# A change to a kernel

A Trainium2 kernel in Tile. Each change is traced through the code before it is run; then its result is given, and at the end why.

## The inputs

From the reference program:

~~~python
D_MODEL = 2048
BATCH = 1
SEQ = 512
DEPTH = 1
CHUNK = 64
N_META = 16
HEAD_DIM = 128
D_ATTN = D_MODEL // 2
ATTN_HEADS = D_ATTN // HEAD_DIM
POOL_WINDOWS = (2, 4, 8, 16)
N_POOL_GROUPS = len(POOL_WINDOWS)
D_POOL = D_MODEL // 2
POOL_GROUP_DIM = D_POOL // N_POOL_GROUPS
D_FF = 11 * D_MODEL // 4
CONV_WIDTH = 3
Q_BLOCK = 128
EPS = 1e-6
SPLIT_SIZES = (D_ATTN, D_ATTN, D_ATTN, ATTN_HEADS, D_POOL, D_MODEL, D_MODEL)
SPLIT_IDX = tuple(int(i) for i in np.cumsum(SPLIT_SIZES)[:-1])
D_IN = sum(SPLIT_SIZES)
F_OFF = 3 * D_ATTN
kernel_name = 'hybrid_fox_pool_convffn'
_drawn_inputs = setup_inputs
def setup_inputs(seed: int = 0) -> dict:
    key = jax.random.key(seed)
    ks = jax.random.split(key, 18)
    f32 = jnp.float32
    nrm = lambda k, shape, s: jax.random.normal(k, shape, f32) * s
    gain = lambda k, n: jnp.ones((DEPTH, n), f32) + nrm(k, (DEPTH, n), 0.02)
    b_in = nrm(ks[4], (DEPTH, D_IN), 0.02)
    f_bias = jax.random.uniform(ks[5], (DEPTH, ATTN_HEADS), f32, 1.0, 5.0)
    b_in = b_in.at[:, F_OFF:F_OFF + ATTN_HEADS].add(f_bias)
    return {
        'x': nrm(ks[0], (BATCH, SEQ, D_MODEL), 1.0),
        'meta_tokens': nrm(ks[1], (N_META, D_MODEL), 1.0),
        'mix_pre_g': gain(ks[2], D_MODEL),
        'w_in': nrm(ks[3], (DEPTH, D_MODEL, D_IN), D_MODEL ** -0.5),
        'b_in': b_in,
        'w_attn_o': nrm(ks[6], (DEPTH, D_ATTN, D_MODEL), D_ATTN ** -0.5),
        'pool_w': nrm(ks[7], (DEPTH, N_POOL_GROUPS, POOL_GROUP_DIM, POOL_GROUP_DIM), POOL_GROUP_DIM ** -0.5),
        'pool_scale': jnp.ones((DEPTH, D_POOL), f32) + nrm(ks[8], (DEPTH, D_POOL), 0.1),
        'w_pool_o': nrm(ks[9], (DEPTH, D_POOL, D_MODEL), D_POOL ** -0.5),
        'w_out': nrm(ks[10], (DEPTH, D_MODEL, D_MODEL), D_MODEL ** -0.5),
        'mix_post_g': gain(ks[11], D_MODEL),
        'ffn_pre_g': gain(ks[12], D_MODEL),
        'w_ffn_up': nrm(ks[13], (DEPTH, D_MODEL, 2 * D_FF), D_MODEL ** -0.5),
        'ffn_conv_w': nrm(ks[14], (DEPTH, CONV_WIDTH, 2 * D_FF), CONV_WIDTH ** -0.5),
        'ffn_conv_b': nrm(ks[15], (DEPTH, 2 * D_FF), 0.02),
        'w_ffn_down': nrm(ks[16], (DEPTH, D_FF, D_MODEL), D_FF ** -0.5),
        'ffn_post_g': gain(ks[17], D_MODEL),
    }
def setup_inputs(seed=0):
    import zlib
    import numpy as np
    out = dict(_drawn_inputs(seed))
    spreads = {}
    factors = {'mix_pre_g': 2.981,
     'mix_post_g': 3.519,
     'ffn_pre_g': 3.493,
     'ffn_conv_b': 3.475,
     'ffn_post_g': 4.884}
    for name, (base, spread) in spreads.items():
        noise = np.random.default_rng([zlib.crc32(name.encode()), seed]).standard_normal(out[name].shape)
        drawn = base * np.exp(spread * noise) if base else spread * noise
        out[name] = __import__('jax').numpy.asarray(drawn.astype(out[name].dtype))
    for name, factor in factors.items():
        out[name] = (out[name] * factor).astype(out[name].dtype)
    return out
~~~

## The kernel

This version passes the check below.

~~~python
from contextlib import ExitStack
import concourse.bass as bass
import concourse.tile as tile
from concourse import mybir
from concourse._compat import with_exitstack
F32 = mybir.dt.float32
F32R = mybir.dt.float32r
AF = mybir.ActivationFunctionType
OP = mybir.AluOpType
AX = mybir.AxisListType
PSUM = bass.MemoryType.PSUM
DRAM = bass.MemoryType.DRAM
RAW, HI, LO = 6, 4, 4
LOOK = 3
NOUT = 6
P = 128
D = 2048
KT = D // P
META = 16
SEQ = 512
L = META + SEQ
T0 = META - 2
NT = L - T0
NA = 258
NB = 256
HB = T0 + NA
H2 = L - NA
XN = L // 2
HK = KT // 2
H = 8
DFF = 5632
FT = DFF // P
GRP = 4
NG = FT // GRP
EPS = 1e-6
NF = 64
NEG = -1e30
SCALE = P ** -0.5
C_BIN = 0
C_G = [64, 80, 96, 112]
C_W = 128
C_B = C_W + 3 * 88
C_PS = C_B + 88
C_BF = C_PS + 8
C_N = C_BF + 1
def f32(ap):
    return ap.bitcast(F32)
@with_exitstack
def block(ctx, tc, xT, win, wf, wao, wpw, wpo, wout, wup, wdn, consts, out):
    nc = tc.nc
    ctx.enter_context(tc.manual_schedule())
    act, dve, pool, pe = nc.scalar, nc.vector, nc.gpsimd, nc.tensor
    cp = ctx.enter_context(tc.tile_pool(name="const", bufs=1))
    fp = ctx.enter_context(tc.tile_pool(name="act", bufs=NF))
    wp = ctx.enter_context(tc.tile_pool(name="wts", bufs=2))
    sp = ctx.enter_context(tc.tile_pool(name="small", bufs=4))
    psum = ctx.enter_context(ExitStack())
    dp = ctx.enter_context(tc.tile_pool(name="dram", bufs=1, space=DRAM))
    def F(name, dt=F32, n=L):
        return fp.tile([P, n], dt, name=name, tag="F")
    banks = []
    def psum_banks(name, single):
        psum.close()
        banks[:] = psum.enter_context(tc.tile_pool(name=name, bufs=8, space=PSUM)), single
    def mm_ps(name):
        return banks[0].tile([P, 1024], F32, name=name, tag="mm", bufs=3)
    def s_ps(name):
        return banks[0].tile([P, 512], F32, name=name, tag="s", bufs=banks[1])
    psum_banks("psum", 8)
    cs = cp.tile([P, C_N], F32, name="cs")
    def col(i, n=1):
        return cs[:, i:i + n]
    order = []
    NC = 4
    qkv = [t for h in range(H) for t in (h, 8 + h, 16 + h)]
    xpairs = list(zip(qkv[NC::2], qkv[NC + 1::2]))
    gates = [(32 + i, 33 + i) for i in range(0, 32, 2)]
    for i in range(4):
        xpairs += [(24 + 2 * i, 25 + 2 * i)] + gates[4 * i:4 * i + 4]
    order += [("in", m) for m in qkv[:NC]]
    order += [("pair", ("in", a), ("in", b)) for a, b in xpairs]
    order += [("pw",)] + [("po", j) for j in range(8)] + [("ao", j) for j in range(8)]
    out_steps = [(i, (0, 1)) for i in range(2, NOUT)] + [(i, (0,)) for i in (0, 1)]
    out_steps += [(i, (0,)) for i in range(NOUT, KT)] + [(i, (1,)) for i in (0, 1, *range(NOUT, KT))]
    order += [("out", i) for i, _ in out_steps]
    NH = 6
    KE, KX = 5, 5
    ups = lambda f0, f1: [("up", s * FT + f) for f in range(f0, f1) for s in (0, 1)]
    order += ups(0, NH) * 2
    order += [("pair", ("up", f), ("up", FT + f)) for f in range(NH, FT)]
    order += [("dn", g, m) for g in range(NG) for m in range(4)]
    srcs = {
        "in": lambda m: win[m], "ao": lambda c: wao[c], "pw": lambda: wpw, "po": lambda c: wpo[c],
        "out": lambda m: wout[m], "up": lambda m: wup[m], "dn": lambda g, m: wdn[g, m],
    }
    loads, units, base = [], [], []
    for key in order:
        base.append(len(units))
        if key[0] == "pair":
            at0 = len(loads)
            for src in key[1:]:
                loads += [(srcs[src[0]](src[1]), c) for c in (0, 1024)]
            units += [(i, at0) for i in ("11", "12", "S2", "S1", "S3", "S4", "22")]
        else:
            for c in (0, 1024):
                units.append(("", len(loads)))
                loads.append((srcs[key[0]](*key[1:]), c))
    raws, sources, ready, sums = {}, {}, {}, {}
    at = {"load": 0, "sum": 0, "hi": 0, "lo": 0, "use": 0, "live": 0}
    NU = len(units)
    NL = len(loads)
    def load_next():
        n = at["load"]
        if n < NL:
            src, c = loads[n]
            raw = wp.tile([P, 1024], F32, name="wraw", tag="wraw", bufs=RAW)
            nc.sync.dma_start(raw, src[:, c:c + 1024])
            raws[n] = raw
            at["load"] += 1
            at["live"] += 1
    def raw_of(n):
        while at["load"] <= n:
            load_next()
        return raws.get(n)
    def drop(n):
        del raws[n]
        at["live"] -= 1
    def load_ahead():
        while at["load"] < NL and at["live"] < RAW:
            load_next()
    def make_source():
        i = at["sum"]
        kind, n = units[i]
        if kind == "":
            sources[i] = raw_of(n)
        else:
            a11, a12, a21, a22 = (raw_of(n + j) for j in range(4))
            if kind == "S2":
                for name in ("S1", "S2"):
                    sums[name] = wp.tile([P, 1024], F32, name="wsum", tag="wsum", bufs=2)
                dve.tensor_tensor(sums["S1"], a21, a22, op=OP.add)
                dve.tensor_tensor(sums["S2"], sums["S1"], a11, op=OP.subtract)
            elif kind == "S3":
                dve.tensor_tensor(a21, a11, a21, op=OP.subtract)
                drop(n)
            elif kind == "S4":
                dve.tensor_tensor(a12, a12, sums["S2"], op=OP.subtract)
            sources[i] = {"11": a11, "12": a12, "S3": a21, "S4": a12, "22": a22}.get(kind) or sums[kind]
        at["sum"] += 1
    def make_hi():
        i = at["hi"]
        while at["sum"] <= i:
            make_source()
        ready[i] = [wp.tile([P, 1024], F32R, name="whi", tag="whi", bufs=HI)]
        act.copy(ready[i][0], sources[i])
        at["hi"] += 1
    def make_lo():
        i = at["lo"]
        while at["hi"] <= i:
            make_hi()
        lo = wp.tile([P, 1024], F32R, name="wlo", tag="wlo", bufs=LO)
        dve.tensor_tensor(lo, sources.pop(i), f32(ready[i][0]), op=OP.subtract)
        ready[i].append(lo)
        kind, n = units[i]
        last = {"": 0, "S3": 2, "S4": 1, "22": 3}.get(kind)
        if last is not None:
            drop(n + last)
        at["lo"] += 1
    def prepare(n, ahead=1, ahead2=None):
        n = min(n, NU - 8)
        while at["lo"] < n:
            make_lo()
            for step, d, make in (("sum", 2 * ahead if ahead2 is None else ahead2, make_source), ("hi", ahead, make_hi)):
                if at[step] < min(at["lo"] + d, NU - 8):
                    make()
    def weights(*key, ahead=1):
        n = at["use"]
        assert order[n] == key, (order[n], key)
        at["use"] += 1
        u = base[n]
        prepare(u + (LOOK if ahead else 1), ahead)
        if ahead:
            load_ahead()
        def w(t):
            if t >= 8 and ahead:
                prepare(u + 1 + LOOK)
                load_ahead()
            c = P * (t % 8)
            hi, lo = ready[u + t // 8]
            return hi[:, c:c + P], lo[:, c:c + P]
        return w
    def pair_weights(*key):
        n = at["use"]
        assert order[n] == ("pair", *key), (order[n], key)
        at["use"] += 1
        u = base[n]
        def unit(i):
            prepare(u + i + 1 + LOOK, 0, 1)
            load_ahead()
            hi, lo = ready[u + i]
            return lambda k: (hi[:, P * k:P * (k + 1)], lo[:, P * k:P * (k + 1)])
        return unit
    def last_weights(i):
        at["quarter"] = at.get("quarter", 2 * NL - 16)
        while at["quarter"] < min(2 * NL, 2 * NL - 16 + i + 5):
            q = at["quarter"]
            raw = raw_of(q // 2)[:, 512 * (q % 2):512 * (q % 2 + 1)]
            hi, lo = F("dh", F32R, 512), F("dl", F32R, 512)
            split(raw, hi, lo)
            last_w.append((hi, lo))
            at["quarter"] += 1
            if q % 2:
                drop(q // 2)
            load_ahead()
        return last_w[i]
    last_w = []
    class Side:
        def __init__(self):
            self.gens, self.wait = [], 0.0
        def add(self, gen):
            self.gens.append(gen)
        def tick(self, us):
            if self.gens:
                self.wait -= us
            while self.gens and self.wait <= 0:
                try:
                    self.wait += next(self.gens[0])
                except StopIteration:
                    self.gens.pop(0)
        def finish(self):
            while self.gens:
                self.wait = 0.0
                self.tick(0.0)
    side, side2 = Side(), Side()
    def split(src, hi, lo):
        act.copy(hi, src)
        dve.tensor_tensor(lo, src, f32(hi), op=OP.subtract)
    def mm3(parts, nk, w, x, more=False):
        us = sum(3 * (xs.stop - xs.start) / 2330.0 for _, xs in parts)
        for k in range(nk):
            wh, wl = w(k)
            xh, xl = x(k)
            for j, (a, b) in enumerate(((wh, xh), (wh, xl), (wl, xh))):
                for po, xs in parts:
                    pe.matmul(po, a, b[:, xs], start=k == 0 and j == 0 and not more,
                              stop=k == nk - 1 and j == 2, skip_group_check=more)
            side.tick(us)
            side2.tick(us)
    ones = cp.tile([P, P], F32, name="ones")
    pool.memset(ones, 1.0)
    ident = cp.tile([P, P], F32, name="ident")
    pool.affine_select(ident, ones, [[1, P]], OP.is_equal, 0.0, base=0, channel_multiplier=-1)
    def rstd_from(accs, dst, n):
        a, s = F("rs_a", n=n), F("rs_s", n=n)
        m = n // 2 if n > 512 else n
        for c in (slice(i, i + m) for i in range(0, n, m)):
            ps = s_ps("ps_rs")[:, :m]
            for j, t in enumerate(accs):
                pe.matmul(ps, ones, t[:, c], start=j == 0, stop=j == len(accs) - 1)
            dve.tensor_scalar(a[:, c], ps, 1.0 / D, EPS, op0=OP.mult, op1=OP.add)
        act.activation(s, a, AF.Sqrt)
        dve.reciprocal(dst, s)
        dve.tensor_tensor(s, a, dst, op=OP.mult)
        dve.scalar_tensor_tensor(s, s, -0.5, dst, op0=OP.mult, op1=OP.mult)
        dve.scalar_tensor_tensor(dst, s, 1.5, dst, op0=OP.add, op1=OP.mult)
    FULL = [(slice(248, 512), slice(0, 264)), (slice(512, 776), slice(264, 528))]
    TAIL = [(slice(254, 512), slice(T0, HB)), (slice(512, 768), slice(HB, L))]
    wfr = cp.tile([P, KT * H + KT], F32, name="wfr")
    xr = [F("xr") for _ in range(KT)]
    nc.sync.dma_start(wfr, wf)
    for k in range(KT):
        nc.sync.dma_start(xr[k], xT[k])
        if k in (1, 7, 13, 15):
            load_next()
        if k == 2:
            nc.sync.dma_start(cs, consts)
    warm = sp.tile([P, 1], F32, name="warm", bufs=1)
    dve.memset(warm, 0.0)
    act.activation(warm, warm, AF.Identity)
    wf_s2 = [wp.tile([P, 8, P], F32R, name="wf_s", tag="wlo", bufs=LO) for _ in range(2)]
    wfr3 = wfr[:, :KT * H].rearrange("p (k m) -> p k m", m=H)
    dve.memset(f32(wf_s2[0]), 0.0)
    pool.memset(f32(wf_s2[1]), 0.0)
    def split_f(t):
        src = wfr3[:, 8 * t:8 * t + 8]
        act.copy(wf_s2[t][:, :, 0:H], src)
        dve.tensor_tensor(wf_s2[t][:, :, 32:32 + H], src, f32(wf_s2[t][:, :, 0:H]), op=OP.subtract)
    xb = {}
    def split_x(k, g):
        for parts in (((0, 0, XN), (1, XN, L)) if k < HK else ((2, 0, L),)):
            e, c0, c1 = parts
            if e < 2:
                t = F("xb", F32R)
                hi, lo = t[:, :XN], t[:, XN:]
                xb[e, k] = hi, lo
            else:
                hi, lo = F("xh", F32R), F("xl", F32R)
                for n in range(2):
                    c = slice(XN * n, XN * (n + 1))
                    xb[n, k] = hi[:, c], lo[:, c]
            act.activation(hi, xr[k][:, c0:c1], AF.Identity, scale=g)
            dve.scalar_tensor_tensor(lo, xr[k][:, c0:c1], g, f32(hi), op0=OP.mult, op1=OP.subtract)
    def x_step(pss, w, k):
        for j, (a, b) in enumerate(((0, 0), (0, 1), (1, 0))):
            for e in range(2):
                pe.matmul(pss[e], w[a], xb[e, k][b], start=k == 0 and j == 0, stop=k == KT - 1 and j == 2)
    xacc = [F("acc"), F("acc")]
    sq = {}
    def square_sum(k):
        if k >= 2:
            (pool if k % 2 else dve).tensor_tensor(xacc[k % 2], xacc[k % 2], sq.pop(k), op=OP.add)
    pf, pq = ([s_ps(n)[:, :XN] for _ in range(2)] for n in ("pf", "pq"))
    w_f = lambda k: wf_s2[k // 8][:, k % 8]
    w_q = None
    for k in range(KT):
        g = wfr[:, KT * H + k:KT * H + k + 1]
        if k == 0:
            split_f(0)
        split_x(k, g)
        if k == 1:
            w_q = weights("in", 0, ahead=0)
            split_f(1)
        if k < 2:
            act.activation(xacc[k], xr[k], AF.Square)
        else:
            sq[k] = F("sq")
            if k % 2:
                pool.tensor_tensor(sq[k], xr[k], xr[k], op=OP.mult)
            else:
                act.activation(sq[k], xr[k], AF.Square)
        if k >= 3:
            square_sum(k - 3)
        for j in range(2):
            for e in range(2):
                pe.matmul(pf[e], w_f(k), xb[e, k][j], start=k == 0 and j == 0, stop=k == KT - 1 and j == 1)
        for kk in ((), (0, 1))[k == 1] if k < 2 else (k,):
            x_step(pq, w_q(kk), kk)
        if k == 7:
            make_lo()
    for k in range(KT - 3, KT):
        square_sum(k)
    rstd = cp.tile([P, L], F32, name="rstd")
    c_dram = dp.tile([H, L], F32, name="c_dram")
    ccol = cp.tile([P, 4, H], F32, name="ccol")
    ccol2 = cp.tile([2, H], F32, name="ccol2")
    cmeta = cp.tile([2, H, META], F32, name="cmeta")
    def norm_x():
        dve.tensor_tensor(xacc[0], xacc[0], xacc[1], op=OP.add)
        yield 8.0
        rstd_from(xacc[:1], rstd, L)
    def forget():
        fx, fa = (wp.tile([P, 1024], F32, name=n, tag="wsum", bufs=2)[:H, :L] for n in ("fx", "fa"))
        fb, fc = (F(n)[:H] for n in ("fb", "fc"))
        for e in range(2):
            c = slice(XN * e, XN * (e + 1))
            act.copy(fa[:, c], pf[e][32:32 + H])
            dve.tensor_tensor(fx[:, c], fa[:, c], pf[e][:H], op=OP.add)
        dve.tensor_tensor(fx, fx, rstd[:H], op=OP.mult)
        act.activation(fx, fx, AF.Identity, bias=cs[:H, C_BF:C_BF + 1])
        act.activation(fa, fx, AF.Abs)
        yield 1.0
        act.activation(fa, fa, AF.Exp, scale=-1.0)
        dve.tensor_scalar(fb, fa, 1.0, None, op0=OP.add)
        act.activation(fc, fb, AF.Ln)
        yield 1.0
        dve.tensor_scalar(fb, fb, -1.0, None, op0=OP.add)
        dve.tensor_tensor(fa, fa, fb, op=OP.subtract)
        dve.tensor_tensor(fc, fc, fa, op=OP.add)
        dve.scalar_tensor_tensor(fx, fx, 0.0, fc, op0=OP.min, op1=OP.subtract)
        yield 1.0
        cur, nxt = fx, fa
        sh = 1
        while sh < L:
            dve.tensor_copy(nxt[:, :sh], cur[:, :sh])
            dve.tensor_tensor(nxt[:, sh:], cur[:, sh:], cur[:, :L - sh], op=OP.add)
            cur, nxt = nxt, (fb if nxt is fa else fa)
            sh *= 2
            yield 1.0
        nc.gpsimd.dma_start(c_dram, cur)
        nc.gpsimd.dma_start(cmeta, c_dram[:, :META].unsqueeze(0).to_broadcast([2, H, META]))
        yield 1.0
    def forget_columns():
        cur = F("fc")[:H]
        nc.gpsimd.dma_start(cur, c_dram)
        pc = s_ps("pc")
        for i in range(4):
            pe.transpose(pc[:, 8 * i:8 * i + 8], cur[:, META + P * i:META + P * (i + 1)], ident[:H, :H])
        dve.tensor_copy(ccol, pc[:, :32].rearrange("p (i h) -> p i h", h=H))
        pc2 = s_ps("pc2")
        pe.transpose(pc2[:2, :H], cur[:, T0:META], ident[:H, :H])
        dve.tensor_copy(ccol2, pc2[:2, :H])
    def strassen(keys, blocks, n, skip=0, late=None):
        unit = pair_weights(*keys)
        a, b, c = (s_ps(x)[:, :n] for x in ("pua", "pub", "puc"))
        zg, zv = F("z"), F("z")
        def product(i, ps, block, more=False):
            mm3([(ps, slice(0, n))], HK, unit(i), blocks[block], more)
        gl, gr, vl, vr = zg[:, :n], zg[:, n:2 * n - skip], zv[:, :n], zv[:, n:2 * n - skip]
        p5 = sp.tile([P, XN], F32, name="snap", tag="snap", bufs=1)[:, :n]
        product(0, a, "11")
        act.copy(gl, a)
        product(1, b, "21")
        if late:
            side.add(late)
        product(2, a, "T2", True)
        act.copy(gr, a[:, skip:])
        dve.tensor_tensor(gl, gl, b, op=OP.add)
        product(3, c, "T1")
        act.copy(p5, c)
        product(4, a, "T3", True)
        act.copy(vr, a[:, skip:])
        product(5, c, "22", True)
        dve.tensor_tensor(vr, vr, p5[:, skip:], op=OP.add)
        product(6, a, "T4", True)
        act.copy(vl, a)
        dve.tensor_tensor(gr, gr, c[:, skip:], op=OP.add)
        return zg, zv
    xts = {}
    qkv_dram = dp.tile([24, P, L], F32, name="qkv_dram")
    sig_dram = dp.tile([32, P, L], F32, name="sig_dram")
    d_dram = dp.tile([8, P, L], F32, name="d_dram")
    def sums_of_x(ks):
        for k in ks:
            for i in (k, HK + k):
                act.activation(xr[i], xr[i], AF.Identity, scale=wfr[:, KT * H + i:KT * H + i + 1])
            yield 2.0
            (b11, b12), (b21, b22) = ((xr[i][:, :XN], xr[i][:, XN:]) for i in (k, HK + k))
            dve.tensor_tensor(b11, b12, b11, op=OP.subtract)
            dve.tensor_tensor(b12, b22, b12, op=OP.subtract)
            h13, h24 = F("h13", F32R), F("h24", F32R)
            act.copy(h13, xr[k])
            dve.tensor_tensor(b22, b22, b11, op=OP.subtract)
            dve.tensor_tensor(b21, b21, b22, op=OP.subtract)
            act.copy(h24, xr[HK + k])
            yield 2.0
            for names, h, t in ((("T1", "T3"), h13, xr[k]), (("T4", "T2"), h24, xr[HK + k])):
                lo = F("lt", F32R)
                dve.tensor_tensor(lo, t, f32(h), op=OP.subtract)
                for j, name in enumerate(names):
                    c = slice(XN * j, XN * (j + 1))
                    xts[name, k] = h[:, c], lo[:, c]
            yield 2.0
    def pools(j, u):
        win_ = 2 << (j // 2)
        a, sh, v = u, 1, 0
        while sh < win_:
            b = F("us")
            if win_ < 16:
                v += sh
                dve.tensor_tensor(b[:, v:], a[:, v:], a[:, v - sh:L - sh], op=OP.add)
            else:
                dve.tensor_copy(b[:, :sh], a[:, :sh])
                dve.tensor_tensor(b[:, sh:], a[:, sh:], a[:, :L - sh], op=OP.add)
            a, sh = b, sh * 2
            yield 2.5
        d = F("d")
        dve.scalar_tensor_tensor(d[:, T0:], a[:, T0:], 1.0 / win_, u[:, T0:], op0=OP.mult, op1=OP.subtract)
        if win_ == 16:
            dve.scalar_tensor_tensor(d[:, T0:T0 + 1], a[:, T0:T0 + 1], 1.0 / (T0 + 1), u[:, T0:T0 + 1],
                                     op0=OP.mult, op1=OP.subtract)
        nc.gpsimd.dma_start(d_dram[j][:, T0:], d[:, T0:])
        yield 2.0
    def x_out(m, z):
        yield 1.0
        if m not in qkv[:NC]:
            dve.tensor_tensor(z, z, rstd, op=OP.mult)
            yield 2.0
        act.activation(z, z, AF.Identity if m < 32 else AF.Sigmoid, bias=col(C_BIN + m))
        if 24 <= m < 32:
            side2.add(pools(m - 24, z))
        else:
            nc.gpsimd.dma_start(qkv_dram[m] if m < 24 else sig_dram[m - 32], z)
            yield 2.0
    def x_evac(m, pss):
        z = F("z")
        for e in range(2):
            c = slice(XN * e, XN * (e + 1))
            dve.tensor_tensor(z[:, c], pss[e], rstd[:, c], op=OP.mult)
        side.add(x_out(m, z))
    def d_loads():
        for j in range(8):
            t = F("d")
            nc.sync.dma_start(t[:, T0:], d_dram[j][:, T0:])
            ds.append(t)
        yield 0.1
    ds = []
    XBLOCKS = {"11": lambda k: xb[0, k], "21": lambda k: xb[0, HK + k], "22": lambda k: xb[1, HK + k]}
    XBLOCKS.update({n: lambda k, n=n: xts[n, k] for n in ("T1", "T2", "T3", "T4")})
    side.add(norm_x())
    side2.add(sums_of_x(range(KX)))
    for m in qkv[1:NC]:
        w = weights("in", m)
        pss = [s_ps("pk")[:, :XN] for _ in range(2)]
        for k in range(KT):
            x_step(pss, w(k), k)
            for lane in (side, side2):
                lane.tick(6 * XN / 2330.0)
        if m == qkv[1]:
            side.finish()
            x_evac(qkv[0], pq)
            side.add(forget())
        x_evac(m, pss)
    side2.finish()
    side2.add(sums_of_x(range(KX, HK)))
    side2.finish()
    for ma, mb in xpairs:
        last = (ma, mb) == xpairs[-1]
        za, zb = strassen((("in", ma), ("in", mb)), XBLOCKS, XN, late=d_loads() if last else None)
        side.add(x_out(ma, za))
        side.add(x_out(mb, zb))
    side.finish()
    side2.finish()
    psum_banks("psum2", 2)
    vmeta = cp.tile([P, H, META], F32, name="vmeta")
    ah, al = [None] * H, [None] * H
    s2 = cp.tile([2, H, META], F32, name="s2")
    def crow_load(h):
        crow = F("crow")
        nc.gpsimd.dma_start(crow, c_dram[h:h + 1, :].to_broadcast([P, L]))
        return crow
    def normalise(s, st, nk):
        dve.reciprocal(st[:, 3:4], st[:, 2:3])
        dve.tensor_scalar(s[:, :nk], s[:, :nk], st[:, 3:4], None, op0=OP.mult)
    def attention(h):
        raw = []
        for i in range(3):
            raw.append(F("qkv"))
            nc.sync.dma_start(raw[i], qkv_dram[8 * i + h])
        crow = crow_load(h)
        yield 3.0
        (qh, ql), (kh, kl) = parts = [(F(n + "h", F32R), F(n + "l", F32R)) for n in "qk"]
        for t, hl in zip(raw, parts):
            split(t, *hl)
        vT = raw[2]
        dve.tensor_copy(vmeta[:, h, :], vT[:, :META])
        ah[h], al[h] = F("ah", F32R), F("al", F32R)
        vh, vl = F("vh", F32R, SEQ), F("vl", F32R, SEQ)
        vmh = sp.tile([META, P], F32R, name="vmh", bufs=2)
        vml = sp.tile([META, P], F32R, name="vml", bufs=2)
        pv = s_ps("pv")
        for j in range(4):
            pe.transpose(pv[:, P * j:P * (j + 1)], vT[:, META + P * j:META + P * (j + 1)], ident)
        split(pv, vh, vl)
        pvm = s_ps("pvm")
        pe.transpose(pvm[:META, :P], vT[:, :META], ident)
        split(pvm[:META, :P], vmh, vml)
        yield 2.0
        p2 = s_ps("p2")
        for j, (a, b) in enumerate(((qh, kh), (qh, kl), (ql, kh))):
            pe.matmul(p2[:, :256], a[:, T0:T0 + P], b[:, :256], start=j == 0, stop=j == 2)
        dve.tensor_copy(s2[:, h, :], p2[:2, :META])
        yield 1.5
        probs = [None] * 4
        for i in (3, 2, 1, 0):
            q0 = META + P * i
            nk = q0 + P
            dd = F("dd")
            act.activation(dd[:, :nk], crow[:, :nk], AF.Identity, scale=-1.0, bias=ccol[:, i, h:h + 1])
            pool.affine_select(dd[:, q0:nk], dd[:, q0:nk], [[-1, P]], OP.is_ge, NEG, base=0, channel_multiplier=1)
            if i < 3:
                ps = s_ps("ps")
                parts = [(ps[:, :max(nk, 256)], slice(0, max(nk, 256)))]
                pss = ps[:, :nk]
            else:
                ps = mm_ps("ps3")
                parts = [(ps[:, po], xs) for po, xs in FULL]
                pss = ps[:, 248:776]
            for j, (a, b) in enumerate(((qh, kh), (qh, kl), (ql, kh))):
                for po, xs in parts:
                    pe.matmul(po, a[:, q0:nk], b[:, xs], start=j == 0, stop=j == 2)
            s = F("s")
            dve.scalar_tensor_tensor(s[:, :nk], pss, SCALE, dd[:, :nk], op0=OP.mult, op1=OP.add)
            st = sp.tile([P, 4], F32, name="st", bufs=6)
            dve.reduce_max(st[:, 0:1], s[:, :nk], axis=AX.X)
            dve.tensor_scalar(st[:, 1:2], st[:, 0:1], -1.0, None, op0=OP.mult)
            act.activation(s[:, :nk], s[:, :nk], AF.Exp, bias=st[:, 1:2], accum_out=st[:, 2:3])
            probs[i] = (s, st, nk)
            yield 2.6
            if i < 3:
                normalise(*probs[i + 1])
        normalise(*probs[0])
        yield 2.5
        pth, ptl = [None] * 4, [None] * 4
        for j in (3, 2, 1, 0):
            pt = (s_ps if j % 2 else mm_ps)("pt")
            for i in range(j, 4):
                pe.transpose(pt[:, P * i:P * (i + 1)], probs[i][0][:, META + P * j:META + P * (j + 1)], ident)
            hi, lo = F("pth", F32R, SEQ), F("ptl", F32R, SEQ)
            if j == 3:
                pool.memset(f32(hi[:, 256:384]), 0.0)
                pool.memset(f32(lo[:, 256:384]), 0.0)
            split(pt[:, P * j:512], hi[:, P * j:], lo[:, P * j:])
            pth[j], ptl[j] = hi, lo
            yield 1.4
        pm = s_ps("pm")
        for i in range(4):
            pe.transpose(pm[:META, P * i:P * (i + 1)], probs[i][0][:, :META], ident)
        mh, ml = F("pth", F32R, SEQ), F("ptl", F32R, SEQ)
        split(pm[:META], mh[:META], ml[:META])
        yield 3.0
        pa = s_ps("pa")
        steps = [(vmh, vml, mh[:META], ml[:META], 0)]
        for j in range(4):
            c = slice(P * j, P * (j + 1))
            steps.append((vh[:, c], vl[:, c], pth[j], ptl[j], min(P * j, 256)))
        for n, (a, b, c, d, q0) in enumerate(steps):
            for j, (u, w) in enumerate(((a, c), (a, d), (b, c))):
                pe.matmul(pa[:, q0:], u, w[:, q0:], start=n == 0 and j == 0, stop=n == 4 and j == 2)
        split(pa, ah[h][:, META:], al[h][:, META:])
        yield 0
    def meta_queries():
        d2 = cp.tile([2, H, META], F32, name="d2")
        dve.tensor_tensor(d2, ccol2.unsqueeze(2).to_broadcast([2, H, META]), cmeta, op=OP.subtract)
        dve.scalar_tensor_tensor(s2, s2, SCALE, d2, op0=OP.mult, op1=OP.add)
        pool.affine_select(s2, s2, [[0, H], [-1, META]], OP.is_ge, NEG, base=T0, channel_multiplier=1)
        m2 = cp.tile([2, H], F32, name="m2")
        z2 = cp.tile([2, H], F32, name="z2")
        dve.reduce_max(m2, s2, axis=AX.X)
        dve.tensor_tensor(s2, s2, m2.unsqueeze(2).to_broadcast([2, H, META]), op=OP.subtract)
        act.activation(s2, s2, AF.Exp)
        dve.reduce_sum(z2, s2, axis=AX.X)
        dve.reciprocal(z2, z2)
        dve.tensor_tensor(s2, s2, z2.unsqueeze(2).to_broadcast([2, H, META]), op=OP.mult)
        mask = cp.tile([P, H, 2], F32, name="mask")
        m1 = cp.tile([P, H, 2], F32, name="m1")
        on = ones[:, :16].rearrange("p (h q) -> p h q", q=2)
        pool.affine_select(m1, on, [[-META, H], [0, 2]], OP.is_ge, 0.0, base=0, channel_multiplier=1)
        pool.affine_select(mask, m1, [[META, H], [0, 2]], OP.is_ge, 0.0, base=META - 1, channel_multiplier=-1)
        yield 4.0
        pt = s_ps("pt2")
        pe.transpose(pt[:, :2], s2.rearrange("q h k -> q (h k)"), ident[:2, :2])
        bd = cp.tile([P, H, 2], F32, name="bd")
        dve.tensor_tensor(bd, pt[:, :2].unsqueeze(1).to_broadcast([P, H, 2]), mask, op=OP.mult)
        vm = cp.tile([P, P], F32, name="vm")
        pvm = s_ps("pvm2")
        pe.transpose(pvm[:, :P], vmeta.rearrange("p h k -> p (h k)"), ident)
        dve.tensor_copy(vm, pvm[:, :P])
        yield 4.0
        pa = s_ps("pa2")
        pe.matmul(pa[:, :16], vm, bd.rearrange("p h q -> p (h q)"), start=True, stop=True)
        for h in range(H):
            split(pa[:, 2 * h:2 * h + 2], ah[h][:, T0:META], al[h][:, T0:META])
        yield 0
    def half_proj(name, w, i, xs_h, xs_l):
        ps = mm_ps(name)
        mm3([(ps[:, po], xs) for po, xs in TAIL], 8, lambda k: w(8 * (i % 2) + k), lambda k: (xs_h[k], xs_l[k]))
        return ps[:, 254:768]
    yh, yl = [], []
    dh, dl = {}, {}
    def pool_out(g, w):
        for a in range(2):
            ps = mm_ps("py")
            mm3([(ps[:, po], xs) for po, xs in TAIL], 2, lambda k: w(4 * g + 2 * a + k),
                lambda k: (dh[2 * g + k], dl[2 * g + k]))
            s = col(C_PS + 2 * g + a)
            hi, lo = F("yh", F32R), F("yl", F32R)
            act.activation(hi[:, T0:], ps[:, 254:768], AF.Identity, scale=s)
            dve.scalar_tensor_tensor(lo[:, T0:], ps[:, 254:768], s, f32(hi[:, T0:]), op0=OP.mult, op1=OP.subtract)
            yh.append(hi)
            yl.append(lo)
    for j, t in enumerate(ds):
        dh[j], dl[j] = F("dh", F32R), F("dl", F32R)
        split(t[:, T0:], dh[j][:, T0:], dl[j][:, T0:])
    ds.clear()
    def lane(n):
        yield 12.0 * n
        for h in range(n, H, 2):
            yield from attention(h)
        if n:
            yield from meta_queries()
    w = weights("pw")
    for g in range(4):
        pool_out(g, w)
        if g == 0:
            forget_columns()
    side.add(lane(0))
    side2.add(lane(1))
    po_dram = dp.tile([KT, P, L], F32, name="po_dram")
    sg = {}
    def gate_load(n):
        if n < 32:
            sg[n] = F("sg")
            nc.sync.dma_start(sg[n], sig_dram[n])
    gate_load(16)
    gate_load(17)
    for j in range(KT):
        if j % 2 == 0:
            w = weights("po", j // 2)
        ps = half_proj("ppo", w, j, yh, yl)
        gate_load(18 + j)
        t = sg.pop(16 + j)
        dve.tensor_tensor(t[:, T0:], t[:, T0:], ps, op=OP.mult)
        nc.gpsimd.dma_start(po_dram[j][:, T0:], t[:, T0:])
    side.finish()
    side2.finish()
    mh, ml = [], []
    pl = {}
    def sum_load(j):
        if j < KT:
            gate_load(j)
            pl[j] = F("pl")
            nc.sync.dma_start(pl[j][:, T0:], po_dram[j][:, T0:])
    sum_load(0)
    sum_load(1)
    for j in range(KT):
        if j % 2 == 0:
            w = weights("ao", j // 2)
        sum_load(j + 2)
        ps = half_proj("pao", w, j, ah, al)
        m, p = sg.pop(j), pl.pop(j)
        dve.tensor_tensor(m[:, T0:], m[:, T0:], ps, op=OP.mult)
        dve.tensor_tensor(m[:, T0:], m[:, T0:], p[:, T0:], op=OP.add)
        mh.append(F("mh", F32R))
        ml.append(F("ml", F32R))
        split(m[:, T0:], mh[j][:, T0:], ml[j][:, T0:])
    HALF = [(0, NA, T0), (H2 - T0, NA, H2)]
    r_dram = dp.tile([KT, P, SEQ], F32, name="r_dram")
    h_dram = dp.tile([2, KT, P, NA], F32, name="h_dram")
    act_dram = dp.tile([FT, P, SEQ], F32, name="act_dram")
    z_dram = dp.tile([2 * NH, P, NA], F32, name="z_dram")
    hb = [[], []]
    mix = [[None] * KT for _ in range(2)]
    macc = [None, None]
    def mixer_out(i, es):
        w = weights("out", i)
        if len(es) == 2:
            big = mm_ps("pw2")
            pss = [big[:, :NA], big[:, 512:512 + NA]]
        else:
            pss = [s_ps("pw")[:, :NA]]
        mm3([(ps, slice(HALF[e][2], HALF[e][2] + NA)) for e, ps in zip(es, pss)], KT, w,
            lambda k: (mh[k], ml[k]))
        for e, ps in zip(es, pss):
            if mix[e][i] is None:
                both = F("mix", n=2 * NA)
                mix[e][i & ~1], mix[e][i | 1] = both[:, :NA], both[:, NA:]
            act.activation(mix[e][i], ps, AF.Identity, scale=col(C_G[1] + i))
            sq = F("sq2", n=NA)
            act.activation(sq, ps, AF.Square)
            if macc[e] is None:
                macc[e] = sq
            else:
                dve.tensor_tensor(macc[e], macc[e], sq, op=OP.add)
    def mixer_norm(e, mix, acc, pace, pace2):
        o, n, c = HALF[e]
        yield 4.0
        rs1, rs2, acc2 = F("rs1", n=NA), F("rs2", n=NA), F("acc3", n=NA)
        xs = [None] * (KT + 3)
        def x_load(i):
            if i < KT:
                xs[i] = F("x2", n=NA)
                nc.sync.dma_start(xs[i], xT[i][:, c:c + n])
        for i in range(3):
            x_load(i)
        rstd_from([acc], rs1, n)
        sqs = [None] * KT
        skip = 2 * e or META - T0
        for i in range(KT + 2):
            yield pace
            if i < KT:
                t = mix[i]
                dve.tensor_tensor(t, t, rs1, op=OP.mult)
            if i > 2:
                (dve if i % 2 else pool).tensor_tensor(acc2, acc2, sqs[i - 2], op=OP.add)
            if i < KT:
                pool.tensor_tensor(t, t, xs[i], op=OP.add)
                xs[i] = None
                x_load(i + 3)
                nc.sync.dma_start(r_dram[i][:, c + skip - META:c + n - META], t[:, skip:])
            if 1 <= i <= KT:
                sqs[i - 1] = F("sq3", n=NA) if i > 1 else acc2
                act.activation(sqs[i - 1], mix[i - 1], AF.Square)
        yield 2.0
        rstd_from([acc2], rs2, n)
        for i in range(KT + 2):
            yield pace2
            if i > 1:
                hl = hb[e][i - 2]
                dve.tensor_tensor(hl[:, NA:], mix[i - 2], f32(hl[:, :NA]), op=OP.subtract)
            if i < KT:
                t = mix[i]
                dve.scalar_tensor_tensor(t, t, col(C_G[2] + i), rs2, op0=OP.mult, op1=OP.mult)
            if 1 <= i <= KT:
                hl = F("h2", F32R, 2 * NA)
                act.copy(hl[:, :NA], mix[i - 1])
                nc.sync.dma_start(h_dram[e, i - 1], mix[i - 1])
                hb[e].append(hl)
    for n, (i, es) in enumerate(out_steps):
        mixer_out(i, es)
        if n == KT - 1:
            side.finish()
            side.add(mixer_norm(0, mix[0], macc[0], 1.7, 1.5))
    side.finish()
    side.add(mixer_norm(1, mix[1], macc[1], 1.7, 1.5))
    psum_banks("psum3", 8)
    ts = {}
    def sums_of_h(ks):
        for k in ks:
            t13, t24 = F("t13", n=2 * NA), F("t24", n=2 * NA)
            for t, parts in ((t13, ((0, k), (1, k))), (t24, ((1, HK + k), (0, HK + k)))):
                for j, (e, i) in enumerate(parts):
                    nc.sync.dma_start(t[:, NA * j:NA * (j + 1)], h_dram[e, i])
            yield 3.0
            b11, b12, b22, b21 = t13[:, :NA], t13[:, NA:], t24[:, :NA], t24[:, NA:]
            dve.tensor_tensor(b11, b12, b11, op=OP.subtract)
            dve.tensor_tensor(b12, b22, b12, op=OP.subtract)
            h13, h24 = F("h13", F32R, 2 * NA), F("h24", F32R, 2 * NA)
            act.copy(h13, t13)
            dve.tensor_tensor(b22, b22, b11, op=OP.subtract)
            dve.tensor_tensor(b21, b21, b22, op=OP.subtract)
            act.copy(h24, t24)
            yield 2.0
            for names, h, t in ((("T1", "T3"), h13, t13), (("T2", "T4"), h24, t24)):
                lo = F("lt", F32R, 2 * NA)
                dve.tensor_tensor(lo, t, f32(h), op=OP.subtract)
                for j, name in enumerate(names):
                    ts[name, k] = h[:, NA * j:NA * (j + 1)], lo[:, NA * j:NA * (j + 1)]
            yield 1.5
    def h_block(e, k):
        hl = hb[e][k]
        return hl[:, :NA], hl[:, NA:]
    BLOCKS = {
        "11": lambda k: h_block(0, k), "21": lambda k: h_block(0, HK + k), "22": lambda k: h_block(1, HK + k),
        "T1": lambda k: ts["T1", k], "T2": lambda k: ts["T2", k],
        "T3": lambda k: ts["T3", k], "T4": lambda k: ts["T4", k],
    }
    yacc = [None] * KT
    def combine(zg, zv, f):
        v, g = F("cv", n=SEQ), F("cv", n=SEQ)
        ms = ((zg, g, f), (zv, v, FT + f))
        for z, a, m in ms:
            act.activation(a, z[:, 2:NT], AF.Identity, scale=col(C_W + 2 * 88 + m), bias=col(C_B + m))
        yield 2.2
        for z, a, m in ms:
            dve.scalar_tensor_tensor(a, z[:, 1:NT - 1], col(C_W + 88 + m), a, op0=OP.mult, op1=OP.add)
            dve.scalar_tensor_tensor(a, z[:, 0:SEQ], col(C_W + m), a, op0=OP.mult, op1=OP.add)
            yield 2.8
        act.activation(g, g, AF.Gelu_apprx_tanh)
        yield 2.8
        dve.tensor_tensor(g, g, v, op=OP.mult)
        nc.gpsimd.dma_start(act_dram[f], g)
        yield 0.1
    def up_half(e, n, m):
        w = weights("up", m)
        ps = s_ps("pu0")[:, :NA]
        z = F("z") if e else F("z0", n=NA)
        if e:
            nc.sync.dma_start(z[:, :NA], z_dram[n])
        mm3([(ps, slice(0, NA))], KT, w, lambda k: h_block(e, k))
        if e:
            act.copy(z[:, NA:NT], ps[:, 2:])
        else:
            act.copy(z, ps)
            nc.gpsimd.dma_start(z_dram[n], z)
        return z
    for e in range(2):
        if e == 1:
            side.finish()
            side2.add(sums_of_h(range(KE)))
        for f in range(NH):
            zg, zv = (up_half(e, 2 * f + j, j * FT + f) for j in (0, 1))
            if e == 1:
                side.add(combine(zg, zv, f))
    side2.finish()
    side2.add(sums_of_h(range(KE, HK)))
    side2.finish()
    acts = [[] for _ in range(NG)]
    def act_group(g):
        ys = []
        for f in range(GRP * g, GRP * (g + 1)):
            y = F("y", n=SEQ)
            nc.sync.dma_start(y, act_dram[f])
            ys.append(y)
        yield 3.0
        for y in ys:
            hi, lo = F("fh", F32R, SEQ), F("fl", F32R, SEQ)
            split(y, hi, lo)
            acts[g].append((hi, lo))
            yield 2.0
    for f in range(NH, FT):
        zg, zv = strassen((("up", f), ("up", FT + f)), BLOCKS, NA, 2, act_group(0) if f == FT - 1 else None)
        side.add(combine(zg, zv, f))
    def down(g, m4, xs, c0, n, sink):
        w = weights("dn", g, m4)
        for a in range(4):
            ps = s_ps("pd")
            mm3([(ps[:, :n], slice(c0, c0 + n))], GRP, lambda k: w(4 * a + k), lambda k: xs[k])
            sink(4 * m4 + a, ps[:, :n])
    def accumulate(i, ps):
        if yacc[i] is None:
            yacc[i] = F("yacc", n=SEQ)
            act.copy(yacc[i], ps)
        else:
            dve.tensor_tensor(yacc[i], yacc[i], ps, op=OP.add)
    for g in range(NG - 1):
        side.finish()
        side.add(act_group(g + 1))
        assert len(acts[g]) == GRP
        for m4 in range(4):
            down(g, m4, acts[g], 0, SEQ, accumulate)
        acts[g] = None
    side.finish()
    def final(c0, accs):
        rr = []
        def r_load(n):
            while len(rr) < min(n, KT // 2):
                i = 2 * len(rr)
                rr.append(F("rr", n=SEQ))
                nc.sync.dma_start(rr[-1].rearrange("p (a n) -> p a n", a=2),
                                  r_dram[i:i + 2, :, c0:c0 + 256].rearrange("a p n -> p a n"))
        r_load(KT // 2 if c0 else 4)
        yield 4.0
        rs3 = F("rs3", n=256)
        rstd_from(accs, rs3, 256)
        ys = [yacc[i][:, c0:c0 + 256] for i in range(KT)]
        def scale(eng, i):
            if c0:
                eng.tensor_tensor(ys[i], ys[i], rs3, op=OP.mult)
            else:
                dve.scalar_tensor_tensor(ys[i], ys[i], col(C_G[3] + i), rs3, op0=OP.mult, op1=OP.mult)
        def add_out(eng, i):
            eng.tensor_tensor(ys[i], ys[i], rr[i // 2][:, 256 * (i % 2):256 * (i % 2) + 256], op=OP.add)
            nc.sync.dma_start(out[i][:, c0:c0 + 256], ys[i])
        for i in range(0, KT - 1, 3):
            for f in (scale, add_out):
                for j, eng in enumerate((dve, dve, pool) if c0 else (dve, pool, pool)):
                    f(eng, i + j)
            r_load(i // 2 + 5)
            yield 2.2
        for f in (scale, add_out):
            f(dve, KT - 1)
    act.activation(warm, warm, AF.Sqrt)
    wl_ = [None] * KT
    for e in range(2):
        c0 = 256 * e
        acc = F("acc4", n=256)
        accs, todo = [acc], []
        def square(i, y):
            sq = F("sq4", n=256) if i else acc
            act.activation(sq, y, AF.Square)
            if e:
                act.activation(y, y, AF.Identity, scale=col(C_G[3] + i))
            if i >= KT - 3:
                accs.append(sq)
            elif i:
                (dve if i % 2 else pool).tensor_tensor(acc, acc, sq, op=OP.add)
        for i in range(KT):
            if e == 0:
                wl_[i] = last_weights(i)
            wh, wl = wl_[i]
            ps = s_ps("pd")
            mm3([(ps[:, :256], slice(c0, c0 + 256))], GRP,
                lambda k: (wh[:, P * k:P * (k + 1)], wl[:, P * k:P * (k + 1)]), lambda k: acts[NG - 1][k])
            y = yacc[i][:, c0:c0 + 256]
            dve.tensor_tensor(y, y, ps[:, :256], op=OP.add)
            todo.append((i, y))
            if i >= 2:
                square(*todo.pop(0))
        for t in todo:
            square(*t)
        side.add(final(c0, accs))
    side.finish()
_ORDER = ["xT", "win", "wf", "wao", "wpw", "wpo", "wout", "wup", "wdn", "consts"]
def _arrange(inputs):
    import numpy as np
    a = {k: np.asarray(v) for k, v in inputs.items()}
    r = np.concatenate([a["meta_tokens"], a["x"][0]], axis=0)
    w_in, b_in = a["w_in"][0], a["b_in"][0]
    cols = np.r_[0:3072, 3080:8200]
    def stationary(w):
        k, m = w.shape
        return w.reshape(k // P, P, m // P, P).transpose(2, 1, 0, 3)
    def pairs(w):
        s = stationary(w)
        return s.reshape(s.shape[0] // 2, 2, P, s.shape[2], P).transpose(0, 2, 1, 3, 4)
    def vec(v):
        return v.reshape(-1, P).T
    wd = a["w_ffn_down"][0].reshape(NG, GRP, P, 4, 4, P).transpose(0, 3, 2, 4, 1, 5)
    bf = np.zeros((P, 1), b_in.dtype)
    bf[:H, 0] = b_in[3072:3080]
    consts = np.concatenate(
        [vec(b_in[cols])] + [vec(a[n]) for n in ("mix_pre_g", "mix_post_g", "ffn_pre_g", "ffn_post_g")]
        + [vec(a["ffn_conv_w"][0][j]) for j in range(3)] + [vec(a["ffn_conv_b"][0]), vec(a["pool_scale"][0]), bf],
        axis=1)
    pw = np.stack([stationary(a["pool_w"][0][g]).transpose(1, 0, 2, 3) for g in range(4)])
    res = {
        "xT": r.T.reshape(KT, P, L),
        "win": stationary(w_in[:, cols]).reshape(64, P, 2048),
        "wf": np.concatenate([w_in[:, 3072:3080].reshape(KT, P, H).transpose(1, 0, 2).reshape(P, KT * H),
                              vec(a["mix_pre_g"][0])], axis=1),
        "wao": pairs(a["w_attn_o"][0]).reshape(8, P, 2048),
        "wpw": pw.transpose(1, 0, 2, 3, 4).reshape(P, 2048),
        "wpo": pairs(a["w_pool_o"][0]).reshape(8, P, 2048),
        "wout": stationary(a["w_out"][0]).reshape(KT, P, 2048),
        "wup": stationary(a["w_ffn_up"][0]).reshape(2 * FT, P, 2048),
        "wdn": wd.reshape(NG, 4, P, 2048),
        "consts": consts,
    }
    return {k: np.ascontiguousarray(v) for k, v in res.items()}
def kernel(**inputs):
    import numpy as np
    import concourse.bacc as bacc
    from concourse.bass_utils import run_bass_kernel_spmd
    arrays = _arrange(inputs)
    nc = bacc.Bacc("TRN2", target_bir_lowering=False, num_devices=1)
    args = [nc.dram_tensor(n, arrays[n].shape, F32, kind="ExternalInput").ap() for n in _ORDER]
    out = nc.dram_tensor("out", (KT, P, SEQ), F32, kind="ExternalOutput").ap()
    with tile.TileContext(nc) as tc:
        block(tc, *args, out)
    r = run_bass_kernel_spmd(nc, [arrays], core_ids=[0])
    got = r.results[0]["out"]
    return np.ascontiguousarray(got.transpose(2, 0, 1).reshape(1, SEQ, D))
~~~

## The check

Each version is built for the chip and then run in the instruction-level simulator with its race detector on. The run must end, and the outputs must be finite and agree with the reference within bounds. A version can fail by a data race, a semaphore race, a deadlock, NaN or inf, wrong values, a read of memory that it has not written, or a refusal by the build. The simulator fills memory that was never written with NaN and refuses most reads of bytes that still belong to an earlier tile. Tile gives a tile its slot at its first write; tiles of one tag take their slots in the order in which the code first writes them, while other ready work may be reordered; a deadlock over slots is found when the kernel is built.

## Change 1, to the kernel above

~~~diff
--- before.py
+++ after.py
@@ -460,23 +460,26 @@
                                      op0=OP.mult, op1=OP.subtract)
         nc.gpsimd.dma_start(d_dram[j][:, T0:], d[:, T0:])
         yield 2.0
-    def x_out(m, z):
+    def x_out(*mz, scaled=False):
         yield 1.0
-        if m not in qkv[:NC]:
-            dve.tensor_tensor(z, z, rstd, op=OP.mult)
-            yield 2.0
-        act.activation(z, z, AF.Identity if m < 32 else AF.Sigmoid, bias=col(C_BIN + m))
-        if 24 <= m < 32:
-            side2.add(pools(m - 24, z))
-        else:
-            nc.gpsimd.dma_start(qkv_dram[m] if m < 24 else sig_dram[m - 32], z)
+        if not scaled:
+            for m, z in mz:
+                dve.tensor_tensor(z, z, rstd, op=OP.mult)
+                yield 1.5
+        yield 6.0
+        for m, z in mz:
+            act.activation(z, z, AF.Identity if m < 32 else AF.Sigmoid, bias=col(C_BIN + m))
+            if 24 <= m < 32:
+                side2.add(pools(m - 24, z))
+            else:
+                nc.gpsimd.dma_start(qkv_dram[m] if m < 24 else sig_dram[m - 32], z)
             yield 2.0
     def x_evac(m, pss):
         z = F("z")
         for e in range(2):
             c = slice(XN * e, XN * (e + 1))
             dve.tensor_tensor(z[:, c], pss[e], rstd[:, c], op=OP.mult)
-        side.add(x_out(m, z))
+        side.add(x_out((m, z), scaled=True))
     def d_loads():
         for j in range(8):
             t = F("d")
@@ -506,8 +509,7 @@
     for ma, mb in xpairs:
         last = (ma, mb) == xpairs[-1]
         za, zb = strassen((("in", ma), ("in", mb)), XBLOCKS, XN, late=d_loads() if last else None)
-        side.add(x_out(ma, za))
-        side.add(x_out(mb, zb))
+        side.add(x_out((ma, za), (mb, zb)))
     side.finish()
     side2.finish()
     psum_banks("psum2", 2)
~~~

### Trace

1. The diff, hunk by hunk.
 - `x_out` takes pairs `*mz` and a flag `scaled`. It touches z tiles (tag "F"), `rstd`, `cs`, `qkv_dram`, `sig_dram`, and through `pools` the "us"/"d" tiles and `d_dram`. Its pauses become 1.0, then 1.5 per scaled z, then 6.0, then 2.0 per z.
 - `x_evac` calls `x_out((m, z), scaled=True)`. The pauses for one early projection are 1.0, 6.0, 2.0, where they were 1.0 and 2.0.
 - The pair loop adds one generator for two z tiles in place of two generators. No PSUM bank or explicit semaphore is named in any hunk.

2. Arithmetic of the hunks. `x_evac` is used only for `qkv[0..3]`, the members of `qkv[:NC]`, and it has already multiplied by `rstd`. `scaled=True` therefore matches the old test `m not in qkv[:NC]`. In `xpairs` every m is outside that list and gets one `dve.tensor_tensor(z, z, rstd, op=OP.mult)`. Bias column, function and DRAM index use the m of the same pair. The operands are the old ones on the same engines, so values and legality close here.

3. Late queue: can `d_loads` come before the last `pools` has written `d_dram`? A product has 8 ticks of 3*264/2330 = 0.34 us, so a Strassen pair gives 56 ticks, about 19 us. A pair's generator asks 14 us. The last pool pair (30, 31) is followed by four gate pairs. Its pools start about 10 us into the first of these and need 12 us each, about 24 us in all, so they end inside the second. `late=d_loads()` is added only in the fourth, after `product(1, b, "21")`. This closes, provided the queue has no backlog by then; an early backlog shrinks about 5 us per pair over 30 pairs.

4. "F" slots in the steady part: the fixed holders are xb for "11" (8 tiles), xb `xh`/`xl` (16) and the xts tiles (4 * 8 = 32), 56 of 64. Eight are left. In the pair after a 16-wide pool pair, u0, u1, two "us" or one "us" and "d", `zg` and `zv` make at most 6. In the next pair, u1, two "us", the preceding pair's two z and `zg` make 6, before those z are sent at about 10 and 12 us. This closes for steady state.

5. Early queue: the new 6.0 pause sits before `forget()`. After `m == qkv[1]`, `side.finish()` leaves the queue empty with wait 0. Then come `x_evac(qkv[0], pq)`, `side.add(forget())`, and `x_evac(m, pss)`, so the order is x_out(qkv[0]), forget, x_out(qkv[1]). The tick in this loop is `6 * XN / 2330.0` = 0.68 us, 16 per m, about 10.9 us.
 Old clock: x_out takes 3, forget's first part runs at 3, the next at 4 and 5, the scan steps at 6, 7, ..., 15, and the DMA at 16.
 New clock: x_out takes 1 + 6 + 2 = 9. Forget's first part runs at 9, the next at 10 and 11, scan steps at 12, 13, ..., 21, and the DMA at 22.

6. What does forget hold? `fx, fa = (wp.tile([P, 1024], F32, name=n, tag="wsum", bufs=2)...)`: both slots of tag "wsum". The scan starts with `cur, nxt = fx, fa` and then alternates `nxt` between fb and fa. Step 1 (sh=1) reads fx and writes fa; step 2 reads fa and writes fb; step 3 writes fa; and so on. With sh = 1..512 there are ten steps, and step 10 reads fa. So fx is finished after step 1, and fa only after step 10.

7. When does the next "wsum" tile get its first write? It comes from `make_source` for kind "S2". Units 0..7 belong to `qkv[:4]`, and the first pair begins at unit 8: 8 "11", 9 "12", 10 "S2". The counters by hand, as (lo, hi, sum):
 - `weights("in", 0, ahead=0)`: prepare(1, 0) gives (1,1,1); `make_lo()` at k == 7 gives (2,2,2).
 - qkv[1], u=2: prepare(5) gives (3,4,4), (4,5,5), (5,6,6). At `w(8)`, prepare(6) gives (6,7,7).
 - qkv[2], u=4: prepare(7) gives (7,8,8). At w(8), prepare(8) gives (8,9,9), which makes source unit 8.
 - qkv[3], u=6: prepare(9) gives (9,10,10), which makes unit 9. At w(8), prepare(10) makes lo 9, then `at["sum"]` = 10 < 10 + 2, so `make_source` runs for unit 10, "S2".
 So `sums["S1"]` and `sums["S2"]` are first written at k = 8 of qkv[3], before that k's tick.

8. Where is forget then? Ticks passed are 16 for qkv[2] and 8 for qkv[3]: 24 * 0.68 = 16.3 us.
 Old: scan step 10 was at 15, so every access of fx and fa was already written in the code, and both slots could be freed.
 New: steps at 12, 13, 14, 15 and 16 are done, five of ten. Steps 6 to 10 follow, and 6, 8 and 10 read fa while 7 and 9 write it.
 The two new tiles need both "wsum" slots. One is fx's, free after step 1. The other is fa's, and its release needs step 10.

9. Can fa's slot come free anyway? The two writes are `dve.tensor_tensor(sums["S1"], a21, a22, op=OP.add)` and `dve.tensor_tensor(sums["S2"], ...)`. Steps 6 to 10 are `dve.tensor_copy` and `dve.tensor_tensor`, also on the Vector engine and later in the code. The Trainium skill's PSUM page says that the VectorE queue is strict FIFO. The kernel opens with `tc.manual_schedule()`, whose name indicates the written order. In that order the write of a sum waits for a slot that only a later instruction of the same queue can release. That is a cycle.
 If the scheduler were free to move the five steps ahead of the blocked write, nothing in their data would forbid it, since they touch only fa and fb. The code does not print what `manual_schedule` permits; a written order is the plainer reading.

10. Could `side` be drained in between? There is no `side.finish()` between `side.add(forget())` and the first Strassen pair. Only `side2.finish()` is called, after the loop. So nothing pulls forget forward.

11. Other readers of delayed work: `crow_load` and `forget_columns` read `c_dram` only after the pair loop and its `side.finish()`, so they still follow the write. `qkv_dram` and `sig_dram` are read after it too. These close.

12. Weighing: values, DRAM order and steady-state "F" slots hold. The pause of 6.0 delays forget by 6 us, past the point where the weight lookahead claims both "wsum" slots. The old margin was about 1.3 us. In written order this is a slot cycle on the Vector queue, met when the kernel is built. The forecast is a deadlock; the doubt is only whether the scheduler may lift the scan over the blocked write.

Verdict before the run: it deadlocks (chance of passing: 8 in 100).

### Result

The version deadlocked.

~~~text
DeadlockException: Deadlock detected!
Tile wraw_982 (needed by I-983, InstDMACopy from kernel.py::117) is waiting for a slot of tag 'wraw' (without tag= or offset=, a tile's tag is its name) of pool 'wts' (bufs=6); all of that tag's slots are held by wraw_461, wraw_463, wraw_465, wraw_536, wraw_623, wraw_693.
Tile wsum_857 (needed by I-859, InstTensorTensor from kernel.py::142) is waiting for a slot of tag 'wsum' (without tag= or offset=, a tile's tag is its name) of pool 'wts' (bufs=2); all of that tag's slots are held by fa_736, wsum_856.
If the tiles on a line above must be live at the same time, raise bufs= for their tag or give some of them another tag.
  line 1010, in kernel: with tile.TileContext(nc) as tc:
~~~

## Trying a fix

Steps 5 to 9 found it: `wsum_857` (S2, written by I-859) waits while `fa_736` and `wsum_856` (S1, in fx's freed slot) hold both "wsum" slots. `wraw_982` likely waits behind that. The new `yield 6.0` must not delay `forget()`; only the pairs should take it.

~~~diff
--- before.py
+++ after.py
@@ -467,5 +467,5 @@
                 dve.tensor_tensor(z, z, rstd, op=OP.mult)
                 yield 1.5
-        yield 6.0
+            yield 6.0
         for m, z in mz:
             act.activation(z, z, AF.Identity if m < 32 else AF.Sigmoid, bias=col(C_BIN + m))
~~~

With `scaled=True` the pauses are again 1.0 and 2.0, so scan step 10 falls at 15, before the sums are first written at 16.3, and both "wsum" slots can be freed. No tile is added. A pair still asks 14 us of about 19, so no backlog builds. The remaining risk is "F" slots, since z lives longer beside the pools; the counted peak of 6 fits the 8 left. Chance of passing: 92 in 100.

The patched version passed the check.

The run confirms that keeping the pause off scaled tiles removes the slot cycle, and that the "F" slots suffice; the patched version was not run on a chip. The patch cures the fault for the check and adds no extra order. It gives up the 6.0 pause for the four early projections only; the pairs keep theirs. The margin is again small, about 1.5 us rather than 1.3 because `wait` starts near -0.16 and not at 0, so another lengthened pause ahead of `forget()` could bring the deadlock back.

## Why change 1 failed

The rule comes from the code and the message: where a tag has no free slot, a new tile's first write needs an old tile's last access, and in this build a last access that stood later in the code, on the same Vector queue as the waiting write, was not moved ahead of it. The passing kernel met this through its pauses alone: `x_out(qkv[0])` cost 3 us, so scan step 10 came at 15, about 1.5 us before S2's unit. No other line tied the scan to that unit.

On a chip. The build stops while the instructions are being ordered, so no program exists and nothing reaches a chip.

The trace in hindsight. The forecast was right, and steps 5 to 8 decided it; their tick, counters and scan order hold on a recount. Step 5 is wrong that `wait` is 0 after `side.finish()`: `norm_x` ends at its twelfth tick with `wait` near -0.16, and `finish` resets `wait` only while a generator is left. The margin in step 12 is therefore about 1.5 us, and five scan steps are still all that precede the sums. Step 9 left open what `manual_schedule` permits. The result settles that for this build: the remaining scan steps were not lifted over the blocked write. The patched version bears out the other half, since it passed with only the 6.0 pause of the four early projections removed; of these only `x_out(qkv[0])` stands ahead of `forget()`. It also agrees with step 4, because the longer pause of the pairs is still there.

To carry over. When a change lengthens a pause in a generator queue, recompute when each later generator on that queue writes its last access to a tile of a small shared tag, and compare it with the tick at which the main code first writes the tile that needs that slot.
